# A change to a kernel

A Trainium2 kernel in Tile. Each change is traced through the code before it is run; then its result is given, and at the end why.

## The inputs

From the reference program:

~~~python
D_MODEL = 1024
BATCH = 1
SEQ = 512
DEPTH = 2
GRID_W = 64
CTX_LEN = 256
EPS = 1e-6
NEG_INF = -1e30
ROPE_THETA = 10000.0
Q_BLOCK = 128
DA_HEADS = 4
DA_HEAD_DIM = 64
DA_QK_WIDTH = DA_HEADS * 2 * DA_HEAD_DIM
DA_V_WIDTH = DA_HEADS * 2 * DA_HEAD_DIM
ROPE_AXIS = DA_HEAD_DIM // 2
ROPE_HALF = ROPE_AXIS // 2
SG_CHUNK = 128
SG_GROUPS = 4
SG_WIDTH = 512
SG_GROUP_DIM = SG_WIDTH // SG_GROUPS
NA_HEADS = 8
NA_HEAD_DIM = 64
NA_WIDTH = NA_HEADS * NA_HEAD_DIM
NA_ROWS_MAX = 8
NA_COLS = 16
N_BRANCH = 3
BRANCH_WIDTH = 512
OFF_KA = 0
OFF_VA = OFF_KA + DA_QK_WIDTH
OFF_KC = OFF_VA + DA_V_WIDTH
OFF_VC = OFF_KC + NA_WIDTH
KV_COLS = OFF_VC + NA_WIDTH
OFF_QA = KV_COLS
OFF_QC = OFF_QA + DA_QK_WIDTH
OFF_ZB = OFF_QC + NA_WIDTH
OFF_GATE = OFF_ZB + 2 * SG_WIDTH
IN_COLS = OFF_GATE + N_BRANCH * D_MODEL
N_GROUPS = 4
EXPERTS_PER_GROUP = 8
N_EXPERTS = N_GROUPS * EXPERTS_PER_GROUP
TOP_K = 2
D_EXPERT = 512
MOE_BLOCK = 128
~~~

The reference program's inputs, by name, type and shape:

~~~text
x: float32 [1, 512, 1024]
c: float32 [1, 1024]
ctx: float32 [1, 256, 1024]
c_ctx: float32 [1024]
w_ada: float32 [2, 1024, 6144]
b_ada: float32 [2, 6144]
g_norm_mix: float32 [2, 1024]
g_norm_ffn: float32 [2, 1024]
w_in: float32 [2, 1024, 7168]
da_lambda: float32 [2, 4, 64]
da_subln_g: float32 [2, 128]
sg_ln_g: float32 [2, 512]
sg_ln_b: float32 [2, 512]
sg_w: float32 [2, 4, 128, 128]
sg_b: float32 [2, 4, 128]
na_rpb: float32 [2, 8, 15, 31]
w_branch: float32 [2, 3, 512, 1024]
w_out: float32 [2, 1024, 1024]
moe_w_group: float32 [2, 1024, 4]
moe_b_group: float32 [2, 4]
moe_w_router: float32 [2, 1024, 32]
moe_b_router: float32 [2, 32]
moe_w_gate: float32 [2, 32, 1024, 512]
moe_w_up: float32 [2, 32, 1024, 512]
moe_w_down: float32 [2, 32, 512, 1024]
g_final: float32 [1024]
~~~

## The kernel

This version passes the check below. Parts that the changes do not touch are left out, as marked.

~~~python
import math
from contextlib import ExitStack
import numpy as np
import concourse.bass as bass
import concourse.tile as tile
from concourse import mybir
from concourse.bass import ds
from concourse._compat import with_exitstack
# ... lines 9 to 14 stand in the diff
AX = mybir.AxisListType
PSUM = bass.MemoryType.PSUM
DRAM = bass.MemoryType.DRAM
D = 1024
KC = 8
TL = 512
TC = 256
T0 = TL + TC
# ... lines 23 to 30 stand in the diff
    def __init__(self, lift=None, **rings):
        self.ops, self.rings, self.lift = [], rings, lift or {}
    def step(self, segs, fn, after=(), take=(), give=(), kind=None, turn=0):
        ways = segs if isinstance(segs, list) else [segs]
        self.ops.append((ways, fn, [x for x in after if x is not None], take, give, (kind, turn)))
        return len(self.ops) - 1
    def run(self):
        n = len(self.ops)
        weight, left, follow = [0.0] * n, [len(op[2]) for op in self.ops], [[] for _ in range(n)]
        for i in reversed(range(n)):
            weight[i] += min(sum(c + 0.2 for _, c in w) for w in self.ops[i][0])
            for j in self.ops[i][2]:
                follow[j].append(i)
                weight[j] = max(weight[j], weight[i])
        for i in range(n):
            kind, turn = self.ops[i][5]
            weight[i] += self.lift.get(kind, 0.0) + turn * self.lift.get("turn", 0.0)
# ... lines 48 to 50 left out
        while todo:
            ready = []
            for i in todo:
                ways, fn, after, take, give, kind = self.ops[i]
                t0 = max([0.0] + [end[j] + 0.15 for j in after])
                for r in take:
                    k = len(taken[r]) - self.rings[r]
                    if k >= 0:
                        t0 = max(t0, given.get((r, taken[r][k]), 1e9))
# ... lines 60 to 88 left out
            for j in follow[i]:
                left[j] -= 1
                if not left[j]:
                    todo.append(j)
        assert len(end) == n
@with_exitstack
def backbone(ctx: ExitStack, tc: tile.TileContext, a, out, dbg=None):
    nc = tc.nc
    dbg = dbg or {}
    V, S, G, PE, SP = nc.vector, nc.scalar, nc.gpsimd, nc.tensor, nc.sync
    const = ctx.enter_context(tc.tile_pool(name="const", bufs=1, reuse_waits="tile"))
    big = ctx.enter_context(tc.tile_pool(name="big", bufs=1, reuse_waits="tile"))
    dram = ctx.enter_context(tc.tile_pool(name="dram", bufs=1, space=DRAM))
    ctx.enter_context(tc.manual_schedule())
    def bt(slot, shape, dt, name):
        return big.tile(shape, dt, tag=f"b{slot}", name=name)
    jp = bt(4, [128, 128], F32, "jp")
    G.iota(jp, pattern=[[1, 128]], base=0, channel_multiplier=-1, allow_small_or_imprecise_dtypes=True)
    ident = const.tile([128, 128], F32, name="ident")
    V.tensor_scalar(ident, jp, 0.0, None, op0=ALU.is_equal)
    tri = const.tile([128, 128], BF, name="tri")
    V.tensor_scalar(tri, jp, 0.0, None, op0=ALU.is_gt)
    onesb = const.tile([128, 128], BF, name="onesb")
    V.memset(onesb, 1.0)
    epst = const.tile([128, 1], F32, name="epst")
    V.memset(epst, EPS)
    mhalf = const.tile([128, 1], F32, name="mhalf")
    V.memset(mhalf, -0.5)
    pidx = const.tile([128, 1], F32, name="pidx")
# ... lines 118 to 127 stand in the diff
    V.memset(cpad, 0.0)
    S.activation(cpad[:, :, 0:2], cvec, AF.Silu)
    vecs = const.tile([128, 4, KC], F32, name="vecs")
    SP.dma_start(vecs, a["gvec"])
    bada = const.tile([128, 2, 48], F32, name="bada")
    SP.dma_start(bada, a["b_ada"])
    gsub = const.tile([128, 2], F32, name="gsub")
    SP.dma_start(gsub, a["gsub"])
    lamv = bt(2, [128, 2, 4, 64], F32, "lamv")
    SP.dma_start(lamv, a["lam"].rearrange("(o l) f d -> o l f d", o=1).to_broadcast([128, 2, 4, 64]))
    rbias = const.tile([128, 2, 36], F32, name="rbias")
    SP.dma_start(rbias, a["rbias"].rearrange("(o l) e -> o l e", o=1).to_broadcast([128, 2, 36]))
    modT = [const.tile([128, 2, 48], F32, name=f"mod{l}") for l in range(2)]
    V.memset(modT[1], 0.0)
    nlam = const.tile([128, 2], F32, name="nlam")
    gpost = const.tile([128, 2], F32, name="gpost")
    lt = bt(3, [128, 2, 2, 64], F32, "lt")
    ls = const.tile([128, 2, 2], F32, name="ls")
    for l in range(2):
        li = 0.8 - 0.6 * math.exp(-0.3 * l)
        for i in range(2):
            V.tensor_mul(lt[:, l, i, :], lamv[:, l, 2 * i, :], lamv[:, l, 2 * i + 1, :])
        V.reduce_sum(ls[:, l, :], lt[:, l], axis=AX.X)
# ... lines 151 to 154 left out
    hnext = dram.tile([TL, D], F32, name="hnext")
# ... lines 156 to 160 left out
    yb = [dram.tile([2 * (T0, TL)[l], D], F32, name=f"yb{l}") for l in range(2)]
    def split(hi, lo, x, eng=None):
        S.copy(hi, x)
        (eng or V).tensor_sub(lo, x, hi.bitcast(F32))
    def rownorm(pool, x, o, more=None):
        if more is None:
            more = pool.tile([128, 3], F32, tag="rn", name="rn", bufs=4)
# ... lines 168 to 182 left out
    def row_bc(t, src, eng=None):
        (eng or SP).dma_start(t, src.rearrange("(o d) -> o d", o=1).to_broadcast([128, D]))
    SV, SH, SL = (0, 1), (2, 3), (4, 5)
    SIDE = (("left", "right"), ("right", "left"))
    def mixer(l, comb):
        last = l == 1
        TT = TL if last else T0
        NT = TT // 128
        st = ExitStack()
        wp = st.enter_context(tc.tile_pool(name=f"w{l}", bufs=3, side=SIDE[l][0], reuse_waits="tile"))
        pps = ExitStack()
        pp = pps.enter_context(tc.tile_pool(name=f"pp{l}", bufs=1, space=PSUM, reuse_waits="tile"))
        nms = ExitStack()
        nm = nms.enter_context(tc.tile_pool(name=f"nm{l}", bufs=1, side=SIDE[l][0], reuse_waits="tile"))
        nps = nms.enter_context(tc.tile_pool(name=f"np{l}", bufs=1, space=PSUM, reuse_waits="tile"))
        mod = modT[l]
        plan = []
# ... lines 200 to 216 left out
        raw, ready, at, pool2, gone = {}, {}, {"n": 0}, {}, set()
# ... lines 218 to 221 left out
        def pump(most=2):
# ... lines 223 to 227 left out
            for i, j in sorted(todo)[:most]:
                k = seq[i]
                src = a["w_" + k[0]][l, k[1]]
                raw[i] = wp.tile([128, KC, 256], F32, tag=f"wr{j}", name="wr", bufs=1)
                SP.dma_start(raw[i], src)
        def wsplit(i, most=2, way=0):
# ... lines 234 to 259 left out
        ns = 1 if last else 2
# ... lines 261 to 311 left out
            ps = nps.tile([128, 512], F32, tag="nt", name="nt", bufs=4)
# ... lines 313 to 324 left out
        def proj_w(w, sub, lo, n, tag="pj"):
# ... lines 326 to 391 left out
        def first_units(comb):
            wv = Weave(nt=4, t=4, pj=2)
            ps_, ts_, ws, pj = {}, {}, {}, {}
            loads, got = {}, {}
            def turn(nt, g):
                ps = ps_[nt, g] = nps.tile([128, 512], F32, tag="nt", name="nt", bufs=4)
# ... lines 398 to 416 left out
            def high(nt, g):
                t, hi, _ = part(nt, g)
                V.tensor_copy(hi, t)
            def low(nt, g, way):
                t, hi, lo = part(nt, g)
# ... lines 422 to 436 left out
            wait = {x: wv.step(((f"dma{i}", 2.0),), lambda: None, [i]) for x, i in loads.items()}
# ... lines 438 to 486 left out
        p1 = p1s.enter_context(tc.tile_pool(name=f"p1{l}", bufs=1, side="left", reuse_waits="tile"))
        T_pool = pps.enter_context(tc.tile_pool(name=f"tp{l}", bufs=1, space=PSUM, reuse_waits="tile"))
        s_pool = pps.enter_context(ExitStack())
        SP_ = {"da": s_pool.enter_context(tc.tile_pool(name=f"sp{l}", bufs=1, space=PSUM, reuse_waits="tile"))}
        Q = [p1.tile([128, 2, 2, TT], F32R, name="Q0")]
        p1.tile([128, TL], F32, tag="sc", name="sc", bufs=4)
        Q.append(p1.tile([128, 2, 2, TT], F32R, name="Q1"))
# ... lines 494 to 507 left out
        def one(eng, cost, fn, after=(), **kw):
            return wv.step(((eng, cost),), fn, after, **kw)
        def pick(ways, fn, after=(), **kw):
            return wv.step([((e, c),) for e, c in ways], lambda w=0: fn(ways[w][0]), after, **kw)
        eng_of = {A_: S, V_: V, G_: G}
        def copy(e, o, i):
            (S.copy if e == A_ else eng_of[e].tensor_copy)(o, i)
        held_e = [one("none", 0.0, lambda: None, take=("E",)) for _ in range(3)]
        cut, used = {}, {}
        def half(i, h):
            c = slice(4 * h, 4 * h + 4)
            return ready[i][0][:, c], ready[i][1][:, c], raw[i][:, c]
        def wcopy(i, h, e):
# ... lines 521 to 523 left out
            hi, _, x = half(i, h)
            copy(e, hi, x)
        def wsub(i, h, e):
            hi, lo, x = half(i, h)
# ... lines 528 to 531 left out
        def splits(i):
            got = [cut[i - 2][1][1] if i - 2 in cut else None]
            x = one("none", 0.0, lambda: None, got)
            got = one(f"dma{i}", 5.5 if got[0] is not None else 0.0, lambda: None, [x])
            cut[i] = []
            prev = cut[i - 1][1][1] if i - 1 in cut else None
            for h in range(2):
                x = pick(((A_, 0.95),), lambda e, h=h: wcopy(i, h, e), [got, prev] + (used.get(i - 2, []) if not h else []), kind='s')
                y = pick(((V_, 1.14), (G_, 2.3)), lambda e, h=h: wsub(i, h, e), [x, prev], kind='s')
                cut[i].append((x, y))
                prev = y
        def prod(i, nm, step_):
            def go(cost, chunks, what, after=()):
                box, x = {}, None
                n = KC // chunks
                for j in range(chunks):
                    k0 = j * n
# ... lines 549 to 559 left out
                    box["ps"] = pp.tile([128, 512], F32, tag="pj", name="pj", bufs=2)
# ... lines 561 to 568 left out
                    box["ps"] = pp.tile([128, 512], F32, tag="pj", name="pjx", bufs=2)
# ... lines 570 to 590 left out
        for nt in range(NT):
# ... lines 592 to 624 left out
            ps = box["ps"] = pp.tile([128, 512], F32, tag="pj", name="sgp", bufs=2)
# ... lines 626 to 652 left out
        def vdrain(nm, u, nt, box, e):
# ... lines 654 to 656 left out
        def values(i, nm):
# ... lines 658 to 660 left out
            for nt in range(6):
                box, f, x = go(2.56, 2, nt, sps if nm == "va" else ())
                x = pick(((A_, 0.26), (V_, 0.34)), lambda e, nt=nt, box=box: vdrain(nm, u, nt, box, e), after=
# ... lines 664 to 680 left out
        def pair(i, n):
# ... lines 682 to 769 left out
        before = {}
# ... lines 771 to 773 left out
        def da_unit(h, qb):
            lat = qb < 4
            nk = T0 if lat else TC
            k0 = 0 if lat else TL
# ... lines 778 to 807 left out
            def TE(i0, i1):
                tr = t["tr", i0] = T_pool.tile([128, 512], F32, tag="tr", name="tr", bufs=2)
# ... lines 810 to 886 left out
        def na_unit(hp, j, ob):
# ... lines 888 to 926 left out
            def TE(m):
                tr = t["tr", m] = T_pool.tile([128, 512], F32, tag="tr", name="tr", bufs=2)
# ... lines 929 to 934 left out
            def AV():
# ... lines 936 to 939 left out
                for b, (c, _, vts) in enumerate(blocks):
                    cc = c if lat else slice(b * 128, (b + 1) * 128)
# ... lines 942 to 992 left out
        def to_na():
            s_pool.close()
            SP_["na"] = s_pool.enter_context(tc.tile_pool(name=f"sn{l}", bufs=1, space=PSUM, reuse_waits="tile"))
# ... lines 996 to 1035 left out
        p2 = p2s.enter_context(tc.tile_pool(name=f"p2{l}", bufs=1, side="left", reuse_waits="tile"))
        pp = p2s.enter_context(tc.tile_pool(name=f"pq{l}", bufs=1, space=PSUM, reuse_waits="tile"))
        ad["jk"] = lambda s, d: p2.tile(s, d, tag="jk", name="jk", bufs=1)
        ad["mt"] = lambda s: p2.tile(s, F32, tag=f"mr{s[0]}", name="mr", bufs=1)
        ad["pt"] = lambda: pp.tile([128, 512], F32, tag="pg", name="mrp", bufs=4)
        mt = None
# ... lines 1042 to 1044 left out
                ps = pp.tile([128, 512], F32, tag="pg", name="pg", bufs=4)
# ... lines 1046 to 1066 left out
        def msplit(k):
            hi, lo, x = mh[k // 4][:, k % 4, :TT], ml[k // 4][:, k % 4, :TT], mt[:, k, :TT]
            S.copy(hi, x)
            (G if k in (2, 4, 6) else V).tensor_sub(lo, x, hi.bitcast(F32))
        for bi, i in enumerate((1, 0, 2)):
# ... lines 1072 to 1080 left out
            for cp in range(4):
# ... lines 1082 to 1088 left out
                bh = p2.tile([128, 4, 256], F32R, tag="bh", name="bh", bufs=2)
                bl = p2.tile([128, 4, 256], F32R, tag="bl", name="bl", bufs=2)
                split(bh, bl, br)
                for sub in range(2):
# ... lines 1093 to 1096 left out
                    if mt is None:
                        mt = p2.tile([128, KC, TT], F32, name="mt")
# ... lines 1099 to 1128 left out
        wo = ts.enter_context(tc.tile_pool(name=f"wo{l}", bufs=1, side="left", reuse_waits="tile"))
        pool2["p"] = wo
        rp = ts.enter_context(tc.tile_pool(name=f"r{l}", bufs=1, side="left", reuse_waits="tile"))
        rqs = ExitStack()
        rq = rqs.enter_context(tc.tile_pool(name=f"rq{l}", bufs=1, space=PSUM, reuse_waits="tile"))
        pp = ts.enter_context(tc.tile_pool(name=f"rps{l}", bufs=1, space=PSUM, reuse_waits="tile"))
        hs = [bt(i, [128, 3, D], F32, "hr") for i in SV]
        rw = rp.tile([128, KC, 36], F32, name="rw")
        route = Router(l, NT, rq)
# ... lines 1138 to 1143 left out
        for nt in range(NT):
# ... lines 1145 to 1153 left out
        def post(n, nt, ps):
# ... lines 1155 to 1157 left out
            st_ = st8[nt]
# ... lines 1159 to 1175 left out
        def turn_(nt):
            x = xnr.pop(nt)
            xt = xts[nt] = rp.tile([128, KC, 128], F32, tag="xt", name="xt", bufs=1)
            for g in range(2):
                tr = pp.tile([128, 512], F32, tag="tr", name="tr", bufs=2)
# ... lines 1181 to 1184 left out
        def logits(nt):
            xt = xts.pop(nt)
            for k in range(KC):
                PE.matmul(route.lps[:, nt, :], xt[:, k, :], rw[:, k, :], start=(k == 0), stop=(k == KC - 1))
        for n in range(2):
            w = outs(n) if n else wout
            def part(nt, ps, ks):
                c = slice(nt * 128, nt * 128 + 128)
                for k in ks:
# ... lines 1194 to 1197 left out
                    PE.matmul(ps, xk(mh, k, c), rl, start=False, stop=False)
                    PE.matmul(ps, xk(ml, k, c), rh, start=False, stop=(k == KC - 1))
            def pout():
                return pp.tile([128, 512], F32, tag="po", name="po", bufs=2)
            if n == 0:
                pss = [pout(), pout()]
                for ks in (range(KC - 1), (KC - 1,)):
                    for nt in range(2):
                        part(nt, pss[nt], ks)
            for nt in range(NT):
# ... lines 1208 to 1211 left out
                else:
                    ps = pout()
                    part(nt, ps, range(KC))
                if n and nt:
                    logits(nt - 1)
                post(n, nt, ps)
        turn_(NT - 1)
        logits(NT - 1)
        ts.close()
        st.close()
        route.stack = rqs
        return hs, route
    class Carve:
        def __init__(self, t):
# ... lines 1226 to 1232 stand in the diff
            v = v if dt == F32 else v.bitcast(dt)[:, :n]
            d = "abcd"[:len(shape) - 1]
            return v.rearrange(f"p ({' '.join(d)}) -> p {' '.join(d)}", **{x: y for x, y in zip(d, shape[1:])})
    class Router:
# ... lines 1237 to 1250 stand in the diff
            V.tensor_tensor(eq, x, self.bc(mx, n), op=ALU.is_equal)
            V.tensor_mul(eq, eq, self.dsc[:, None, :n].to_broadcast([128, N, n]))
            km = self.rp.tile([128, N], F32, name=nm + "k")
            V.reduce_max(km, eq, axis=AX.X)
            V.tensor_tensor(eq, eq, self.bc(km, n), op=ALU.is_equal)
            return eq
        @staticmethod
# ... lines 1258 to 1281 stand in the diff
            def t_(shape, nm, dt=F32):
                return rp.tile([128] + shape, dt, name=nm)
            self.dsc = t_([8], "dsc")
            V.tensor_scalar(self.dsc, io128[:, 0:8], -1.0, 8.0, op0=ALU.mult, op1=ALU.add)
            lg = t_([NT, 36], "lg")
            V.tensor_add(lg, self.lps, rbias[:, l:l + 1, :].to_broadcast([128, NT, 36]))
            glog = lg[:, :, 0:4]
            gmx = t_([NT], "gmx")
            V.reduce_max(gmx, glog, axis=AX.X)
            goh = self.first(glog, gmx, 4, "g")
            es4 = t_([NT, 4, 8], "es4")
            gb = goh.rearrange("p t (g o) -> p t g o", o=1).to_broadcast([128, NT, 4, 8])
            V.tensor_mul(es4, lg[:, :, 4:36].rearrange("p t (g e) -> p t g e", g=4), gb)
            es = t_([NT, 8], "es")
            V.tensor_reduce(es, es4.rearrange("p t g e -> p t e g"), axis=AX.X, op=ALU.add)
            tmx = []
            for k in range(2):
                mx = t_([NT], f"mx{k}")
                V.reduce_max(mx, es, axis=AX.X)
                oh = self.first(es, mx, 8, f"t{k}")
                if k == 0:
                    V.scalar_tensor_tensor(es, oh, NEG, es, op0=ALU.mult, op1=ALU.add)
                V.tensor_mul(self.OH[:, k].rearrange("p t (g e) -> p t g e", g=4), gb,
                             oh.rearrange("p t (o e) -> p t o e", o=1).to_broadcast([128, NT, 4, 8]))
                tmx.append(mx)
            OHs = t_([NT, NE], "ohs", BF)
            V.tensor_add(OHs, self.OH[:, 0], self.OH[:, 1])
            for nt in range(NT):
                for n2 in range(nt):
                    PE.matmul(self.pos_ps[:, nt, :], onesb, OHs[:, n2, :], start=(n2 == 0), stop=False)
# ... lines 1312 to 1327 stand in the diff
            dd = t_([NT], "dd")
            V.tensor_sub(dd, tmx[1], tmx[0])
            S.activation(dd, dd, AF.Exp)
            gw = t_([NT], "gw")
            V.reduce_sum(gw, ge, axis=AX.X)
            den = t_([NT], "den")
            V.scalar_tensor_tensor(den, dd, 1.0, gw, op0=ALU.add, op1=ALU.mult)
# ... lines 1335 to 1357 stand in the diff
            cur = 0
            for sft in (1, 2, 4, 8, 16):
                V.tensor_copy(end[:, 1 - cur, :sft], end[:, cur, :sft])
                V.tensor_add(end[:, 1 - cur, sft:], end[:, cur, sft:], end[:, cur, :NE - sft])
                cur = 1 - cur
            endc = end[:, cur]
            yield
            base = t_([NE], "base")
            V.tensor_sub(base, endc, ex)
            cmp = t_([nov, NE], "cmp")
            V.tensor_tensor(cmp, endc[:, None, :].to_broadcast([128, nov, NE]), bc(io128[:, 0:nov], NE), op=ALU.is_le)
# ... lines 1369 to 1561 stand in the diff
                SP.dma_start(nxt[u], a["w_in"][1, u])
        grow = p.tile([128, 2, D], F32, tag="ex", name="grow", bufs=2)
        for s in range((NT + 3) // 4):
            row_bc(grow[:, s, :], rows(l, 3)[s])
        if last:
            gfin = p.tile([128, D], F32, tag="ex", name="gfin", bufs=2)
# ... lines 1568 to 1585 stand in the diff
        def hrow(nt):
            return hs[nt // 3][:, nt % 3, :] if nt < 4 else hc[:, nt - 4, :]
        class Combine:
            def __init__(self):
                self.rn, self.dg, self.done = {}, {}, set()
                self.nxt = [] if last else nxt
            def load(self, nt):
                t = raw_tile("en" if nt in (3, 4) else "ew")
# ... lines 1594 to 1600 stand in the diff
                S.activation(y[:, 1, :], y[:, 1, :], AF.Copy, scale=route.topw[:, 1, nt:nt + 1])
            def add(self, nt):
                if nt not in self.done:
                    self.pre(nt)
                y = y2[nt]
                V.scalar_tensor_tensor(y[:, 0, :], y[:, 0, :], route.topw[:, 0, nt:nt + 1], y[:, 1, :],
                                       op0=ALU.mult, op1=ALU.add)
                V.tensor_mul(y[:, 0, :], y[:, 0, :], grow[:, nt // 4, :])
            def resid(self, nt, way):
                (V, G)[way].tensor_add(hrow(nt), hrow(nt), y2[nt][:, 0, :])
            def square(self, nt):
                self.rn[nt] = p.tile([128, 3], F32, tag="rn", name="rn", bufs=6)
                S.activation(y2[nt][:, 1, :], hrow(nt), AF.Square, accum_out=self.rn[nt][:, 0:1])
            def root(self, nt):
                self.rn[nt] = rownorm(None, None, None, self.rn[nt])
            def diag(self, nt):
                self.dg[nt] = y2[nt][:, 0, :128]
                V.tensor_scalar_mul(self.dg[nt], ident, self.rn[nt])
            def h(self, nt):
                return hrow(nt)
            def final(self, nt):
                y = y2[nt][:, 0, :]
                V.scalar_tensor_tensor(y, hrow(nt), self.rn[nt], gfin, op0=ALU.mult, op1=ALU.mult)
                SP.dma_start(out[nt * 128:(nt + 1) * 128, :], y)
# ... lines 1625 to 1634 left out
    for nt in range(4):
# ... lines 1636 to 1648 left out
def _units():
    ka, va, kc, vc, qa, qc, zb, gt = 0, 512, 1024, 1536, 2048, 2560, 3072, 4096
# ... lines 1651 to 1662 left out
def _rope():
    t = np.arange(512)
    row = (t // 64).astype(np.float32)
    col = (t % 64).astype(np.float32)
# ... lines 1667 to 1676 left out
def _na_index():
# ... lines 1678 to 1680 left out
    for qo, ko in (((0, 1), (0, 7, 1, 2)), ((2, 3), (1, 2, 3, 4)), ((6, 7), (0, 7, 5, 6))):
# ... lines 1682 to 1684 left out
        dr = k[None, :, 0] - q[:, None, 0] + 7
# ... lines 1686 to 1688 left out
def arrays(i):
# ... lines 1690 to 1712 left out
    dr, dc, ok = _na_index()
# ... lines 1714 to 1741 left out
~~~

## The check

Each version is built for the chip and then run in the instruction-level simulator with its race detector on. The run must end, and the outputs must be finite and agree with the reference within bounds. A version can fail by a data race, a semaphore race, a deadlock, NaN or inf, wrong values, a read of memory that it has not written, or a refusal by the build. The simulator fills memory that was never written with NaN and refuses most reads of bytes that still belong to an earlier tile. Tile gives a tile its slot at its first write; tiles of one tag take their slots in the order in which the code first writes them, while other ready work may be reordered; a deadlock over slots is found when the kernel is built.

## Change 1, to the kernel above

~~~diff
--- before.py
+++ after.py
@@ -9,6 +9,7 @@
 F32 = mybir.dt.float32
 F32R = mybir.dt.float32r
 BF = mybir.dt.bfloat16
+F16 = mybir.dt.float16
 I32 = mybir.dt.int32
 AF = mybir.ActivationFunctionType
 ALU = mybir.AluOpType
@@ -23,8 +24,11 @@
 EPS = 1e-6
 NEG = -1e30
 NE = 32
-C = 96
-NOV = (15, 10)
+C = 128
+SOLO = (8, 6)
+NST = 2
+NOV = (23, 15)
+FIRST = 262144.0
 OOB = 1.0e6
 SWAP = [i ^ 16 for i in range(32)]
 class Weave:
@@ -118,10 +122,19 @@
     G.iota(pidx, pattern=[[0, 1]], base=0, channel_multiplier=1, allow_small_or_imprecise_dtypes=True)
     io128 = const.tile([128, 128], F32, name="io128")
     G.iota(io128, pattern=[[1, 128]], base=0, channel_multiplier=0, allow_small_or_imprecise_dtypes=True)
-    num1 = const.tile([128, 2, 6], F32, name="num1")
-    G.iota(num1, pattern=[[1, 2], [2, 6]], base=1, channel_multiplier=0, allow_small_or_imprecise_dtypes=True)
-    num2 = const.tile([128, 2, 6], F32, name="num2")
-    G.iota(num2, pattern=[[0, 2], [1, 6]], base=1, channel_multiplier=0, allow_small_or_imprecise_dtypes=True)
+    tokn = []
+    for n in (T0 // 128, TL // 128):
+        tokn.append(const.tile([128, 2, n], F32, name=f"tokn{n}"))
+        G.iota(tokn[-1], pattern=[[n * 128, 2], [128, n]], base=1, channel_multiplier=1,
+               allow_small_or_imprecise_dtypes=True)
+    krow = const.tile([128, NE], F32, name="krow")
+    V.tensor_scalar(krow, io128[:, :NE], -1.0, float(NE - 1), op0=ALU.mult, op1=ALU.add)
+    V.tensor_scalar_add(krow[:, :NST], krow[:, :NST], FIRST)
+    kcol = const.tile([128, 1], F32, name="kcol")
+    V.tensor_scalar(kcol, pidx, -1.0, float(NE - 1), op0=ALU.mult, op1=ALU.add)
+    V.tensor_scalar_add(kcol[:NST], kcol[:NST], FIRST)
+    ecol = const.tile([128, 1], BF, name="ecol")
+    V.tensor_copy(ecol, pidx)
     cvec = const.tile([128, KC, 2], F32, name="cvec")
     SP.dma_start(cvec, a["cond"])
     cpad = bt(5, [128, KC, 32], F32, "cpad")
@@ -1226,7 +1239,7 @@
             self.t, self.o = t, 0
         def tile(self, shape, dt, name=None):
             n = int(np.prod(shape[1:]))
-            w = (n + 1) // 2 if dt == BF else n
+            w = (n + 1) // 2 if dt in (BF, F16) else n
             v = self.t[:shape[0], self.o:self.o + w]
             self.o += w
             assert self.o <= self.t.shape[1]
@@ -1237,14 +1250,21 @@
         def __init__(self, l, NT, rq):
             self.l, self.NT, self.rq = l, NT, rq
             self.lps = rq.tile([128, NT, 36], F32, tag="l", name="lps")
-            pi = rq.tile([128, (NT + 4) * NE], F32, name="pps").rearrange("p (t e) -> p t e", e=NE)
-            self.pos_ps, self.ips = pi[:, :NT + 1], pi[:, NT + 1:]
+            pi = rq.tile([128, (NT + 5) * NE], F32, name="pps").rearrange("p (t e) -> p t e", e=NE)
+            self.pos_ps, self.ips, self.rank_ps, self.erow_ps, self.cc = (
+                pi[:, :NT + 1], pi[:, NT + 1], pi[:, NT + 2], pi[:1, NT + 3], pi[:NE, NT + 4, 0:1])
             self.OH = const.tile([128, 2, 6, NE], BF, name="OH")[:, :, :NT, :]
             self.pk = const.tile([128, 2, 6], F32, name="pk")[:, :, :NT]
+            self.d = const.tile([128, 2, 6], F32, name="past")[:, :, :NT]
             self.cnt = const.tile([128, NE], F32, name="cnt")
+            self.rank = const.tile([128, NE], F32, name="rank")
+            self.eid = const.tile([1, NE], I32, name="eid")
             self.topw = const.tile([128, 2, 6], F32, name="topw")[:, :, :NT]
-            self.gi = const.tile([C, NE], I32, name="gi")
-            self.si = const.tile([C, NE], I32, name="si")
+            self.H = SOLO[l]
+            self.P = (NE - self.H) // 2
+            self.ns = self.H + self.P
+            self.gi = const.tile([C, SOLO[0] + (NE - SOLO[1]) // 2], I32, name="gi")[:, :self.ns]
+            self.si = const.tile([C, SOLO[0] + (NE - SOLO[1]) // 2], I32, name="si")[:, :self.ns]
         def first(self, x, mx, n, nm):
             N = self.NT
             eq = self.rp.tile([128, N, n], F32, name=nm + "e")
@@ -1258,24 +1278,25 @@
         def bc(x, n):
             N = x.shape[1]
             return x.rearrange("p (t o) -> p t o", o=1).to_broadcast([128, N, n])
-        def slots(self, rp, oh, pk, out):
-            NT, n = self.NT, oh.shape[3]
-            bo = rp.tile([128, 3, 2, NT, n], BF, name=f"bo{n}")
-            V.tensor_scalar(bo[:, 0], oh, pidx, None, op0=ALU.mult)
-            for j, c in ((1, num1), (2, num2)):
+        def over(self, x, n):
+            return x.rearrange("p k (t o) -> p k t o", o=1).to_broadcast([128, 2, self.NT, n])
+        def along(self, n):
+            return io128[:, None, None, :n].to_broadcast([128, 2, self.NT, n])
+        def column(self, rp, col, n, nm):
+            oh = rp.tile([128, 2, self.NT, n], F16, name=nm)
+            V.tensor_tensor(oh, self.along(n), self.over(col, n), op=ALU.is_equal)
+            V.tensor_mul(oh, oh, self.over(tokn[self.l], n))
+            return oh
+        def fill(self, po, oh, out, n, pair=None):
+            parts = [(out[:, :n], slice(0, 128), slice(0, n))]
+            if pair:
+                parts.append((out[64:128, pair[0]], slice(0, 64), pair[1]))
+            i, m = 0, len(parts) * 2 * self.NT
+            for o, sl, cl in parts:
                 for k in range(2):
-                    V.tensor_mul(bo[:, j, k], oh[:, k], self.bc(c[:, k, :NT], n))
-                yield
-            pk = pk()
-            po = [rp.tile([128, NT, C], BF, name=f"po{n}{k}") for k in range(2)]
-            for k in range(2):
-                V.tensor_tensor(po[k], io128[:, None, :C].to_broadcast([128, NT, C]), self.bc(pk[:, k], C),
-                                op=ALU.is_equal)
-            yield
-            for k in range(2):
-                for nt in range(NT):
-                    PE.matmul(out[:C], po[k][:, nt, :], bo[:, :, k, nt, :], start=(k == 0 and nt == 0),
-                              stop=(k == 1 and nt == NT - 1))
+                    for nt in range(self.NT):
+                        PE.matmul(o, po[:, k, nt, sl], oh[:, k, nt, cl], start=(i == 0), stop=(i == m - 1))
+                        i += 1
         def choose(self):
             l, NT, bc = self.l, self.NT, self.bc
             self.rp = rp = Carve(bt(SL[1], [128, 3072], F32, "route"))
@@ -1312,16 +1333,37 @@
                 PE.matmul(self.pos_ps[:, nt, :], tri, OHs[:, nt, :], start=(nt == 0), stop=True)
             for nt in range(NT):
                 PE.matmul(self.pos_ps[:, NT, :], onesb, OHs[:, nt, :], start=(nt == 0), stop=(nt == NT - 1))
-            def pk():
-                tmp = t_([2, NT, NE], "tmp")
-                for k in range(2):
-                    V.tensor_mul(tmp[:, k], self.pos_ps[:, :NT], self.OH[:, k])
-                V.reduce_sum(self.pk, tmp, axis=AX.X)
-                return self.pk
-            for _ in self.slots(rp, self.OH, pk, self.ips):
-                pass
-            self.index(rp, self.ips, NE, self.gi, self.si)
+            for nt in range(NT):
+                PE.matmul(self.cc, OHs[:, nt, :], onesb[:, 0:1], start=(nt == 0), stop=(nt == NT - 1))
+            keyc, keyr, rk = t_([1], "keyc")[:NE], t_([NE], "keyr")[:NE], t_([1], "rk")[:NE]
+            V.scalar_tensor_tensor(keyc, self.cc, float(NE), kcol[:NE], op0=ALU.mult, op1=ALU.add)
+            V.scalar_tensor_tensor(keyr, self.pos_ps[:NE, NT, :], float(NE), krow[:NE], op0=ALU.mult, op1=ALU.add)
+            V.tensor_scalar(keyr, keyr, keyc, None, op0=ALU.is_gt)
+            V.reduce_sum(rk, keyr, axis=AX.X)
+            perm, dr = t_([NE], "perm", BF)[:NE], t_([NE], "dr", BF)[:NE]
+            V.tensor_scalar(dr, ident[:NE, :NE], rk, None, op0=ALU.mult)
+            V.tensor_scalar(perm, io128[:NE, :NE], rk, None, op0=ALU.is_equal)
+            PE.matmul(self.rank_ps, onesb[:NE, :], dr, start=True, stop=True)
+            PE.matmul(self.erow_ps, ecol[:NE, 0:1], perm, start=True, stop=True)
+            V.tensor_copy(self.eid, self.erow_ps)
+            tmp = t_([2, NT, NE], "tmp")
+            V.tensor_mul(tmp, self.OH, self.pos_ps[:, None, :NT, :].to_broadcast([128, 2, NT, NE]))
+            V.reduce_sum(self.pk, tmp, axis=AX.X)
+            po = t_([2, NT, C], "po", F16)
+            V.tensor_tensor(po, self.along(C), self.over(self.pk, C), op=ALU.is_equal)
+            r = t_([2, NT], "r")
+            V.tensor_mul(tmp, self.OH, self.rank_ps[:, None, None, :].to_broadcast([128, 2, NT, NE]))
+            V.reduce_sum(r, tmp, axis=AX.X)
+            v = t_([2, NT], "v")
+            V.tensor_scalar(v, r, float(self.H), -64.0, op0=ALU.is_lt, op1=ALU.mult)
+            V.tensor_add(self.d, self.pk, v)
+            V.tensor_scalar(v, self.d, 64.0, 99.0, op0=ALU.is_ge, op1=ALU.mult)
+            V.tensor_add(r, r, v)
+            oh = self.column(rp, r, NE, "oh")
+            self.fill(po, oh, self.ips, self.ns, (slice(self.H, self.ns), slice(self.ns, NE)))
+            self.index(rp, self.ips, self.ns, self.gi, self.si)
             V.tensor_copy(self.cnt, self.pos_ps[:, NT, :])
+            V.tensor_copy(self.rank, self.rank_ps)
             ge = t_([NT, 4], "ge")
             V.tensor_sub(ge, glog, bc(gmx, 4))
             S.activation(ge, ge, AF.Exp)
@@ -1335,23 +1377,26 @@
             V.reciprocal(self.topw[:, 0], den)
             V.tensor_mul(self.topw[:, 1], self.topw[:, 0], dd)
         def index(self, rp, ps, n, gi, si):
-            emp = rp.tile([C, n], F32, name=f"emp{n}")
-            V.tensor_scalar(emp, ps[:C, 2, :], 0.0, OOB, op0=ALU.is_equal, op1=ALU.mult)
-            num = rp.tile([C, 3, n], F32, name=f"num{n}")
-            V.tensor_copy(num, ps[:C])
-            V.scalar_tensor_tensor(emp, num[:, 0, :], -128.0, emp, op0=ALU.add, op1=ALU.add)
-            V.scalar_tensor_tensor(gi, num[:, 2, :], 128.0, emp, op0=ALU.mult, op1=ALU.add)
-            V.scalar_tensor_tensor(si, num[:, 1, :], 128.0, emp, op0=ALU.mult, op1=ALU.add)
+            ps = ps[:, :n]
+            emp, num = rp.tile([C, n], F32, name=f"emp{n}"), rp.tile([C, n], F32, name=f"num{n}")
+            V.tensor_scalar(emp, ps, 0.0, OOB, op0=ALU.is_equal, op1=ALU.mult)
+            V.scalar_tensor_tensor(num, ps, -1.0, emp, op0=ALU.add, op1=ALU.add)
+            V.tensor_scalar(emp, ps, self.NT * 128 + 0.5, -128.0 * self.NT, op0=ALU.is_gt, op1=ALU.mult)
+            V.tensor_add(gi, num, emp)
+            V.tensor_copy(si, num)
         def further(self, rp):
             l, NT, bc = self.l, self.NT, self.bc
             nov = NOV[l]
             cnt = self.cnt
+            most = -(-(NT * 128 - 64) // C)
             def t_(shape, nm, dt=F32):
                 return rp.tile([128] + shape, dt, name=nm)
-            ex = t_([NE], "ex")
-            V.tensor_scalar(ex, cnt, float(C), None, op0=ALU.is_gt)
-            for i in range(2, -(-NT * 128 // C)):
-                V.scalar_tensor_tensor(ex, cnt, float(C * i), ex, op0=ALU.is_gt, op1=ALU.add)
+            past, ex = t_([NE], "past"), t_([NE], "ex")
+            V.tensor_scalar(past, self.rank, float(self.H), -64.0, op0=ALU.is_lt, op1=ALU.mult)
+            V.scalar_tensor_tensor(past, cnt, -64.0, past, op0=ALU.add, op1=ALU.add)
+            V.tensor_scalar(ex, past, 0.0, None, op0=ALU.is_gt)
+            for i in range(1, most):
+                V.scalar_tensor_tensor(ex, past, float(C * i), ex, op0=ALU.is_gt, op1=ALU.add)
             yield
             end = t_([2, NE], "end")
             V.tensor_copy(end[:, 0], ex)
@@ -1369,193 +1414,198 @@
             ebf = t_([nov], "ebf")
             V.reduce_sum(ebf, cmp, axis=AX.X)
             V.tensor_scalar_min(ebf, ebf, float(NE - 1))
-            self.ebi = const.tile([128, 15], I32, name="ebi")[:, :nov]
+            self.ebi = const.tile([128, NOV[0]], I32, name="ebi")[:, :nov]
             V.tensor_copy(self.ebi, ebf)
             self.novi = const.tile([128, 1], I32, name="novi")
             V.tensor_copy(self.novi, endc[:, NE - 1:NE])
             yield
-            ips = self.rq.tile([128, 3, nov], F32, tag="l", name="ips2")
-            tmp = t_([NT, NE], "tmp2")
-            pk = self.pk
-            bk = t_([2, NT], "bk")
-            for k in range(2):
-                V.tensor_mul(tmp, self.OH[:, k], base[:, None, :].to_broadcast([128, NT, NE]))
-                V.reduce_sum(bk[:, k], tmp, axis=AX.X)
+            ips = self.rq.tile([128, nov], F32, tag="l", name="ips2")
+            tmp, bk, qk, d = t_([2, NT, NE], "tmp2"), t_([2, NT], "bk"), t_([2, NT], "qk"), self.d
+            V.tensor_mul(tmp, self.OH, base[:, None, None, :].to_broadcast([128, 2, NT, NE]))
+            V.reduce_sum(bk, tmp, axis=AX.X)
             yield
-            qk = t_([2, NT], "qk")
-            V.tensor_scalar(qk, pk, float(C), None, op0=ALU.is_ge)
-            for i in range(2, -(-NT * 128 // C)):
-                V.scalar_tensor_tensor(qk, pk, float(C * i), qk, op0=ALU.is_ge, op1=ALU.add)
-            V.scalar_tensor_tensor(pk, qk, float(-C), pk, op0=ALU.mult, op1=ALU.add)
+            V.tensor_scalar_add(d, d, -64.0)
+            V.tensor_scalar(qk, d, 0.0, None, op0=ALU.is_ge)
+            for i in range(1, most):
+                V.scalar_tensor_tensor(qk, d, float(C * i), qk, op0=ALU.is_ge, op1=ALU.add)
+            V.scalar_tensor_tensor(d, qk, float(-C), d, op0=ALU.mult, op1=ALU.add)
+            V.tensor_scalar_add(d, d, float(C))
             yield
             V.tensor_add(bk, bk, qk)
-            V.tensor_scalar(qk, qk, 0.0, float(nov + 1), op0=ALU.is_equal, op1=ALU.mult)
+            V.tensor_scalar(qk, qk, 0.0, 99.0, op0=ALU.is_equal, op1=ALU.mult)
             V.scalar_tensor_tensor(bk, bk, -1.0, qk, op0=ALU.add, op1=ALU.subtract)
-            oh = t_([2, NT, nov], "ov")
-            for k in range(2):
-                V.tensor_tensor(oh[:, k], io128[:, None, 0:nov].to_broadcast([128, NT, nov]), bc(bk[:, k], nov),
-                                op=ALU.is_equal)
+            oh = self.column(rp, bk, nov, "ov")
             yield
-            yield from self.slots(rp, oh, lambda: pk, ips)
+            po = t_([2, NT, C], "po2", F16)
+            V.tensor_tensor(po, self.along(C), self.over(d, C), op=ALU.is_equal)
             yield
-            self.gv = const.tile([C, 15], I32, name="gv")[:, :nov]
-            self.sv = const.tile([C, 15], I32, name="sv")[:, :nov]
+            self.fill(po, oh, ips, nov)
+            yield
+            self.gv = const.tile([C, NOV[0]], I32, name="gv")[:, :nov]
+            self.sv = const.tile([C, NOV[0]], I32, name="sv")[:, :nov]
             self.index(rp, ips, nov, self.gv, self.sv)
     def moe(l, hs, route):
         last = l == 1
         TT = TL if last else T0
         NT = TT // 128
         gi, si = route.gi, route.si
-        NRAW, LA = 7, 3
+        RP, RE = 7, 8
+        NRAW = RP + RE
         ms, es_ = ExitStack(), ExitStack()
         p = ms.enter_context(tc.tile_pool(name=f"m{l}", bufs=1, side=SIDE[l][0], reuse_waits="tile"))
         ep = es_.enter_context(tc.tile_pool(name=f"e{l}", bufs=1, side=SIDE[l][1], reuse_waits="tile"))
-        fp = es_.enter_context(tc.tile_pool(name=f"f{l}", bufs=1, side=SIDE[l][1], reuse_waits="tile"))
         pp = es_.enter_context(tc.tile_pool(name=f"eps{l}", bufs=1, space=PSUM, reuse_waits="tile"))
         wview = [a[n][l].rearrange("e (p k) f -> e p k f", p=128) for n in ("w_gate", "w_up", "w_down")]
         KK = (8, 8, 4)
+        H, P, ns = route.H, route.P, route.ns
         def raw_tile(tag):
-            return p.tile([128, 2048], F32, tag=tag, name=tag, bufs=NRAW - 4 if tag == "ew" else 2)
+            return p.tile([128, 2048], F32, tag=tag, name=tag, bufs=RP - 4 if tag == "ew" else 2)
+        def ring(i):
+            if i < RP:
+                return raw_tile("ew" if i < RP - 4 else "en" if i < RP - 2 else "ex")
+            return ep.tile([128, 2048], F32, tag="er", name="er", bufs=RE)
         class Stream:
-            def __init__(self, units, dyn):
-                self.units, self.dyn = units, dyn
-                self.nraw = NRAW - 4 if dyn else NRAW
-                self.raw, self.par = {}, {}
-                self.nl = self.ns = self.nu = 0
+            def __init__(self, units, regs=None):
+                self.units, self.regs = units, regs
+                self.room = NRAW if regs is None else RE
+                self.raw = {}
+                self.nl = self.nu = 0
+            def expert(self, x):
+                if self.regs is not None:
+                    return ds(self.regs[x], 1)
+                if x < NST:
+                    return slice(x, x + 1)
+                if x not in places:
+                    places[x] = SP.value_load(route.eid[0:1, x:x + 1], min_val=0, max_val=NE - 1)
+                return ds(places[x], 1)
             def loads(self, upto):
                 while self.nl < min(upto, len(self.units)):
-                    e, mat, half = self.units[self.nl]
+                    x, mat, half = self.units[self.nl]
                     kk = KK[mat] // 2
-                    i = 0 if self.dyn else self.nl % NRAW
-                    t = raw_tile("ew" if i < NRAW - 4 else "en" if i < NRAW - 2 else "ex")
-                    src = wview[mat][ds(e, 1) if self.dyn else slice(e, e + 1), :, half * kk:(half + 1) * kk, :]
+                    t = ring(self.nl % NRAW if self.regs is None else RP)
+                    src = wview[mat][self.expert(x), :, half * kk:(half + 1) * kk, :]
                     SP.dma_start(t.rearrange("p (k f) -> p k f", k=kk), src.rearrange("o p k f -> (o p) k f"))
-                    self.raw[self.nl] = (t, kk)
+                    self.raw[self.nl] = t.rearrange("p (k f) -> p k f", k=kk)
                     self.nl += 1
-            def splits(self, upto, eng=None):
-                while self.ns < min(upto, len(self.units)):
-                    self.loads(self.ns + 1)
-                    t, kk = self.raw.pop(self.ns)
-                    h = ep.tile([128, 2048], F32R, tag="eh", name="eh", bufs=LA + 1)
-                    lo = ep.tile([128, 2048], F32R, tag="el", name="el", bufs=LA + 1)
-                    S.copy(h, t)
-                    (eng or V).tensor_sub(lo, t, h.bitcast(F32))
-                    self.par[self.ns] = (h.rearrange("p (k f) -> p k f", k=kk), lo.rearrange("p (k f) -> p k f", k=kk))
-                    self.ns += 1
-                    self.loads(self.ns + self.nraw)
             def get(self, *want):
                 i = self.nu
-                assert self.units[i][1:] == want
+                assert self.units[i] == want, (self.units[i], want)
                 self.nu += 1
-                self.splits(i + 1)
-                w = self.par.pop(i)
-                return w
+                self.loads(i + 1)
+                return self.raw.pop(i)
             def ahead(self):
-                self.splits(self.nu + LA)
-        def order(es):
-            r = []
-            for x, e in enumerate(es):
-                r += [(e, 0, 0), (e, 1, 0), (e, 0, 1), (e, 1, 1)]
-                if x:
-                    r += [(es[x - 1], 2, 0), (es[x - 1], 2, 1)]
-            return r + [(es[-1], 2, 0), (es[-1], 2, 1)]
+                self.loads(self.nu + self.room)
+        def members(j):
+            return (j,) if j < H else (j, j + P)
+        def order(steps):
+            def downs(m):
+                return [(x, 2, half) for half in range(2) for x in m]
+            r, prev = [], ()
+            for m in steps:
+                r += [(x, mat, half) for half in range(2) for mat in range(2) for x in m]
+                r += downs(prev)
+                prev = m
+            return r + downs(prev)
+        plan = list(range(NST))
+        solo, pair = list(range(NST, H)), list(range(H, ns))
+        for i in range(len(pair)):
+            plan.append(pair[i])
+            if (i + 1) * len(solo) // len(pair) > i * len(solo) // len(pair):
+                plan.append(solo[(i + 1) * len(solo) // len(pair) - 1])
+        assert sorted(plan) == list(range(ns))
+        places = {}
         b0, b1 = [bt(i, [128, 3072], F32, "mx") for i in SH]
-        xg = [b0[:C, i * D:(i + 1) * D] for i in range(2)]
-        yo_ = [b0[:C, 2 * D:3 * D], b1[:C, 0:D]]
-        sl_ = [b1[:C, D + i * 512:D + i * 512 + 512] for i in range(2)]
-        hd_ = [b1[:C, 2 * D + i * 512:2 * D + i * 512 + 512] for i in range(2)]
-        st_ = Stream(order(list(range(NE))), False)
-        st_.loads(NRAW)
-        st_.splits(1)
-        st_.splits(3, G)
-        route.choose()
-        bh, bl = [bt(i, [128, 3072], F32R, "mt") for i in SL]
-        xth, xtl = [[b[:, i * D:i * D + KC * C].rearrange("p (a b) -> p a b", a=KC) for i in range(2)] for b in (bh, bl)]
-        hth, htl = [[b[:, 2 * D + i * 512:2 * D + i * 512 + 4 * C].rearrange("p (a b) -> p a b", a=4) for i in range(2)]
-                    for b in (bh, bl)]
-        tn = {"x": 0, "h": 0}
+        xg = [b0[:, i * D:(i + 1) * D] for i in range(2)]
+        yo_ = [b0[:, 2 * D:3 * D], b1[:, 0:D]]
+        sl_ = [b1[:, D + i * 512:D + i * 512 + 512] for i in range(2)]
+        hd_ = [b1[:, 2 * D + i * 512:2 * D + i * 512 + 512] for i in range(2)]
         for x in xg:
             G.memset(x, 0.0)
+        st_ = Stream(order([members(j) for j in plan]))
+        st_.loads(6 * NST)
+        route.choose()
+        st_.loads(NRAW)
+        bh = bt(SL[0], [128, 3072], F32, "mt")
+        xt_ = [bh[:, i * D:i * D + D].rearrange("p (a b) -> p a b", a=KC) for i in range(2)]
+        ht_ = [bh[:, 2 * D + i * 512:2 * D + i * 512 + 512].rearrange("p (a b) -> p a b", a=4) for i in range(2)]
+        tn = {"x": 0, "h": 0}
+        HALVES = (slice(0, 64), slice(64, 128))
         def gather(t, idx):
             G.indirect_dma_start(out=t, out_offset=None, in_=xs[l],
                                  in_offset=bass.IndirectOffsetOnAxis(ap=idx, axis=0),
                                  bounds_check=TT - 1, oob_is_err=False)
         def xpose(t):
-            hi, lo = xth[tn["x"] % 2], xtl[tn["x"] % 2]
+            xt = xt_[tn["x"] % 2]
             tn["x"] += 1
             for g in range(2):
                 tr = pp.tile([128, 512], F32, tag="tr", name="tr", bufs=2)
                 for i in range(4):
-                    PE.transpose(tr[:, i * C:(i + 1) * C], t[:, 4 * g + i::8], ident[:C, :C])
-                s = slice(4 * g, 4 * g + 4)
-                split(hi[:, s].rearrange("p a b -> p (a b)"), lo[:, s].rearrange("p a b -> p (a b)"), tr[:, :4 * C])
-            return hi, lo
-        def gateup(x, st_, i, mid=None):
-            hi, lo = x
+                    PE.transpose(tr[:, i * C:(i + 1) * C], t[:, 4 * g + i::8], ident)
+                (V.tensor_copy, S.copy)[g](xt[:, 4 * g:4 * g + 4].rearrange("p a b -> p (a b)"), tr)
+            return xt
+        def product(ps, lt, ws, k0, n, kk, c=slice(None)):
+            for k in range(n):
+                for i, w in enumerate(ws):
+                    r = slice(None) if len(ws) == 1 else HALVES[i]
+                    pos = {} if len(ws) == 1 else {"tile_position": (0, 64 * i)}
+                    PE.matmul(ps[r], lt[:, k0 + k, r], w[:, k, c], start=(k0 + k == 0), stop=(k0 + k == kk - 1), **pos)
+        def gateup(x, st_, m, i, mid=None):
             pg = pp.tile([128, 512], F32, tag="g", name="pg", bufs=1)
             pu = pp.tile([128, 512], F32, tag="u", name="pu", bufs=1)
             for half in range(2):
                 for mat, ps in ((0, pg), (1, pu)):
-                    w = st_.get(mat, half)
-                    for k in range(4):
-                        kc = 4 * half + k
-                        PE.matmul(ps[:C], hi[:, kc, :], w[0][:, k, :], start=(kc == 0), stop=False)
-                        PE.matmul(ps[:C], hi[:, kc, :], w[1][:, k, :], start=False, stop=False)
-                        PE.matmul(ps[:C], lo[:, kc, :], w[0][:, k, :], start=False, stop=(kc == 7))
+                    product(ps, x, [st_.get(y, mat, half) for y in m], 4 * half, 4, KC)
                     st_.ahead()
                 if half == 0 and mid is not None:
                     mid()
             sl, hd = sl_[i % 2], hd_[i % 2]
-            S.activation(sl, pg[:C], AF.Silu)
-            V.tensor_mul(hd, sl, pu[:C])
+            S.activation(sl, pg, AF.Silu)
+            V.tensor_mul(hd, sl, pu)
             return hd
         def hpose(hd):
             tr = pp.tile([128, 512], F32, tag="tr", name="trh", bufs=2)
             for i in range(4):
-                PE.transpose(tr[:, i * C:(i + 1) * C], hd[:, i::4], ident[:C, :C])
-            hi, lo = hth[tn["h"] % 2], htl[tn["h"] % 2]
+                PE.transpose(tr[:, i * C:(i + 1) * C], hd[:, i::4], ident)
+            ht = ht_[tn["h"] % 2]
             tn["h"] += 1
-            split(hi.rearrange("p a b -> p (a b)"), lo.rearrange("p a b -> p (a b)"), tr[:, :4 * C])
-            return hi, lo
-        def down(hh, st_, i, idx):
-            hi, lo = hh
+            V.tensor_copy(ht.rearrange("p a b -> p (a b)"), tr)
+            return ht
+        def down(ht, st_, m, i, idx):
             pd = pp.tile([128, 1024], F32, tag="d", name="pd", bufs=1)
             for half in range(2):
-                w = st_.get(2, half)
+                ws = [st_.get(y, 2, half) for y in m]
                 for o in range(2):
                     c = slice(o * 512, o * 512 + 512)
-                    for k in range(2):
-                        f = 2 * half + k
-                        PE.matmul(pd[:C, c], hi[:, f, :], w[0][:, k, c], start=(f == 0), stop=False)
-                        PE.matmul(pd[:C, c], hi[:, f, :], w[1][:, k, c], start=False, stop=False)
-                        PE.matmul(pd[:C, c], lo[:, f, :], w[0][:, k, c], start=False, stop=(f == 3))
+                    product(pd[:, c], ht, ws, 2 * half, 2, 4, c)
                 st_.ahead()
             y = yo_[i % 2]
-            for o in range(2):
-                c = slice(o * 512, o * 512 + 512)
-                S.copy(y[:, c], pd[:C, c])
+            S.copy(y[:, :512], pd[:, :512])
+            V.tensor_copy(y[:, 512:], pd[:, 512:])
             G.indirect_dma_start(out=yb[l], out_offset=bass.IndirectOffsetOnAxis(ap=idx, axis=0), in_=y,
                                  in_offset=None, bounds_check=2 * TT - 1, oob_is_err=False)
         gather(xg[0], gi[:, 0:1])
         x = xpose(xg[0])
-        gather(xg[1], gi[:, 1:2])
+        gather(xg[1], gi[:, plan[1]:plan[1] + 1])
         hd = None
-        more = route.further(fp)
-        for e in range(NE):
+        more = route.further(Carve(bt(SL[1], [128, 3072], F32, "route2")))
+        for i, j in enumerate(plan):
             box = {}
             def mid():
-                if e:
+                if i:
                     box["hh"] = hpose(hd)
-            nhd = gateup(x, st_, e, mid)
-            if e + 1 < NE:
-                x = xpose(xg[(e + 1) % 2])
-                if e + 2 < NE:
-                    gather(xg[e % 2], gi[:, e + 2:e + 3])
-            if e:
-                down(box["hh"], st_, e - 1, si[:, e - 1:e])
+            nhd = gateup(x, st_, members(j), i, mid)
+            if i + 1 < ns:
+                x = xpose(xg[(i + 1) % 2])
+                if i + 2 < ns:
+                    n = plan[i + 2]
+                    gather(xg[i % 2], gi[:, n:n + 1])
+            if i:
+                n = plan[i - 1]
+                down(box["hh"], st_, members(n), i - 1, si[:, n:n + 1])
             hd = nhd
-            if e >= 1:
+            if i >= 1:
                 next(more, None)
+        assert next(more, 0) == 0
         if not last:
             nxt = [raw_tile("en").rearrange("p (k c) -> p k c", k=KC) for _ in range(2)]
             for u in range(2):
@@ -1568,18 +1618,18 @@
             row_bc(gfin, a["g_final"])
         else:
             hc = p.tile([128, 2, D], F32, tag="ex", name="hc", bufs=2)
-        down(hpose(hd), st_, NE - 1, si[:, NE - 1:NE])
+        n = plan[-1]
+        down(hpose(hd), st_, members(n), ns - 1, si[:, n:n + 1])
         nb = nc.values_load(route.novi[0:1, 0:1], min_val=0, max_val=NOV[l])
         with tc.For_i(0, nb, 1) as b:
             er = SP.value_load(route.ebi[0:1, ds(b, 1)], min_val=0, max_val=NE - 1)
-            ii = fp.tile([C, 2], I32, name="ii")
+            ii = ep.tile([C, 2], I32, name="ii")
             V.tensor_copy(ii[:, 0:1], route.gv[:, ds(b, 1)])
             V.tensor_copy(ii[:, 1:2], route.sv[:, ds(b, 1)])
             gather(xg[0], ii[:, 0:1])
-            s1 = Stream(order([er]), True)
-            s1.loads(s1.nraw)
-            s1.splits(LA)
-            down(hpose(gateup(xpose(xg[0]), s1, 0)), s1, 0, ii[:, 1:2])
+            s1 = Stream(order([(0,)]), [er])
+            s1.loads(s1.room)
+            down(hpose(gateup(xpose(xg[0]), s1, (0,), 0)), s1, (0,), 0, ii[:, 1:2])
         es_.close()
         route.stack.close()
         y2 = {}
@@ -1594,7 +1644,7 @@
                 y2[nt] = t.rearrange("p (k d) -> p k d", k=2)
                 if nt == 4:
                     SP.dma_start(hc, hctx.rearrange("(k p) d -> p k d", k=2))
-                SP.dma_start(y2[nt], yb[l][2 * nt * 128:2 * (nt + 1) * 128, :].rearrange("(k p) d -> p k d", k=2))
+                SP.dma_start(y2[nt], yb[l].rearrange("(k n p) d -> n p k d", k=2, p=128)[nt])
             def pre(self, nt):
                 y = y2[nt]
                 self.done.add(nt)
~~~

### Trace

1. Hunks in order.
 - Constants: F16 is added; C 96→128, SOLO (8, 6), NST 2, NOV (23, 15), FIRST 262144.
 - Setup: `num1/num2` give way to `tokn`, `krow`, `kcol`, `ecol`.
 - Carve: F16 counts as two bytes.
 - Router `__init__`: bank `pps` gains `rank_ps`, `erow_ps`, `cc`; new const tiles `past`, `rank`, `eid`; `gi`/`si` have ns columns.
 - `slots` becomes `over/along/column/fill`.
 - `choose`: experts are ranked, `eid` is written, and `fill` runs with paired halves.
 - `index`, `further`: new numbering and overflow past 64 or 128.
 - `moe`: raw fp32 weights without splits, a ring of 15 (7 in `p`, 8 in `er`), a `Stream` with register-held experts, pairs on column tiles 0 and 64, a new loop body.
 - `load`: `yb` is read as (k n p).

2. Numbering. `tokn` holds k·T + 128·nt + p + 1, at most 1536 for layer 0. F16 holds integers exactly to 2048, and each slot receives one token. `si = ps - 1` is k·T + token; `gi` subtracts T when ps > T + 0.5. `"(k n p) d -> n p k d"` reads row k·T + 128·nt + p. The two agree. An empty slot gives 999999, above both bounds checks. This closes.

3. Bank `pps`. (6 + 5)·32 = 352 fp32 = 1408 bytes, inside one 2 KiB bank. The Trainium skill's PSUM page says that a start clears the bits over the whole bank for the written quadrants, but leaves data. Are two groups open at once? The order is pos groups, cnt, cc, rank, erow, then `fill`, each ended before the next begins. In `fill` only i = 0 has start, over all 128 partitions and ns columns; the second part adds into rows 64:128, columns H:ns, whose bits the first part set. This closes for the values.

4. Pair layout. For l = 0: H = 8, P = 12, ns = 20; rank 8+j shares column 8+j with rank 20+j. For r < 8, v = -64 and d = pk - 64; d ≥ 64 means pk ≥ 128, so r gains 99 and leaves the table. For r ≥ 8 the limit is pk ≥ 64. A token of rank 20+j with pk < 64 is placed by `po[:, k, nt, 0:64]` into rows 64:128. `product` uses `HALVES[1]` for member 1, so rows 64:128 meet that member's weights. This agrees.

5. Rank keys. `keyc` is 32·cc + 31 - e, plus 262144 for e < 2; `keyr` is the same over columns. All values are below 2^24, so exact and distinct. Experts 0 and 1 hold ranks 0 and 1, but in which order? The same FIRST is added to both, so with cnt1 > cnt0 expert 1 gets rank 0. `if x < NST: return slice(x, x + 1)` treats rank 0 as expert 0. Whenever cnt1 > cnt0 in either layer, tokens of experts 0 and 1 get each other's weights. This depends on the drawn inputs: a possible fault of values.

6. `eid`. `PE.matmul(self.erow_ps, ecol[:NE, 0:1], perm, ...)` gives row r = the expert of rank r, and `V.tensor_copy(self.eid, self.erow_ps)` in `choose` is its only write; `__init__` only makes the tile. Its reader is `SP.value_load(route.eid[0:1, x:x + 1], ...)` in `Stream.expert`, for x ≥ 2.

7. Can a load before `choose` reach x ≥ 2? The lines are
 `st_ = Stream(order([members(j) for j in plan]))`, `st_.loads(6 * NST)`, `route.choose()`.
 6·NST = 12, so units 0 to 11 are loaded before `choose`. The question is whether the first 12 units belong to experts 0 and 1 only.
 `plan` for l = 0 begins [0, 1]; the loop then appends `pair[0]` = 8 first. At i = 0 it tests 1·6 // 12 = 0 > 0, false, so no solo is added yet. plan[2] = 8 and members(8) = (8, 20).
 `order` by hand:
 - step (0,): units 0-3 are (0,0,0), (0,1,0), (0,0,1), (0,1,1); `downs(())` adds nothing.
 - step (1,): units 4-7 are expert 1's gate and up; `downs((0,))` adds units 8 and 9: (0,2,0), (0,2,1).
 - step (8, 20): units 10 and 11 are (8,0,0), (20,0,0), with six more to unit 17; only then does `downs((1,))` come, at units 18 and 19.
 So only 10 units precede the first ranked expert, since expert 1's two down halves are delayed behind the next step.

8. Following units 10 and 11. In `loads`, `while self.nl < min(upto, len(self.units))` runs with nl = 10 and 11 under upto = 12. `self.expert(8)`: regs is None, 8 ≥ NST, 8 not in `places`, so `value_load(route.eid[0:1, 8:9])` is issued; likewise `[0:1, 20:21]`. Does anything stop this earlier? Both ring indices, 10 and 11, are below NRAW = 15, so no slot limit applies, and the loop has no other guard.

9. Could a dependency place that read after the write? The read stands in the code before `choose`, so the later `tensor_copy` is at most a write after a read; no producer for the read exists in layer 0. Could older data serve? `eid` is a const tile; in layer 0 nothing has written it under any name. Its register would also be cached in `places[8]` and `places[20]` and used for all six loads of each of those experts, so even a tolerated read would fetch the wrong weights. The fault is certain and independent of the routing.

10. Layer 1 repeats it: H = 6, P = 13, ns = 19; plan[2] = 6 with members (6, 19), again at units 10 and 11.

11. Remaining places, briefly. Ring order: loads go to 15 tiles in turn, and `ahead` sets upto = nu + 15, so a tile is reused only after its unit was taken and its matmuls written. `get` order for a pair is (half, mat, member), matching `order`; `downs` iterates half then member, matching `down`.

12. Column tiles: `ps[64:128]` with `(0, 64)` names the output's own start partition, as the Trainium skill's TensorE page requires. The two starts clear different quadrants of the bank, so the halves do not clear each other's bits.

13. `further`: it has nine `yield`s, and `next(more, None)` is called ns - 1 = 19 or 18 times, so the generator ends and the assert holds. `route2` takes the SL[1] slot after `choose` has used it.

14. `xg`: `G.memset` now precedes `choose`, in slots of SH, apart from `route` in SL[1]. The first gather follows, so rows skipped by the bounds check hold zeros. This closes.

15. Weighing. The swap of ranks 0 and 1 in step 5 depends on the counts and would show only at the end. The `eid` read of steps 7 to 9 comes first, in layer 0, on every schedule: memory that nothing has written is read into an address register. The forecast is a failure as a read of never-written memory; a refusal of that read already at build time is the lesser alternative.

Verdict before the run: it reads memory that it has not written, or goes out of bounds (chance of passing: 4 in 100).

### Result

The version read memory that it had not written, or went out of bounds.

~~~text
RuntimeError: Attempt to read data for sbuf tensor eid_7437 (id: 596) accessed memory that's uninitialized
~~~

## Why change 1 failed

Another version passed the same check. Against the failing version:

~~~diff
--- before.py
+++ after.py
@@ -129,10 +129,10 @@
                allow_small_or_imprecise_dtypes=True)
     krow = const.tile([128, NE], F32, name="krow")
     V.tensor_scalar(krow, io128[:, :NE], -1.0, float(NE - 1), op0=ALU.mult, op1=ALU.add)
-    V.tensor_scalar_add(krow[:, :NST], krow[:, :NST], FIRST)
+    V.tensor_scalar_mul(krow[:, :NST], krow[:, :NST], FIRST)
     kcol = const.tile([128, 1], F32, name="kcol")
     V.tensor_scalar(kcol, pidx, -1.0, float(NE - 1), op0=ALU.mult, op1=ALU.add)
-    V.tensor_scalar_add(kcol[:NST], kcol[:NST], FIRST)
+    V.tensor_scalar_mul(kcol[:NST], kcol[:NST], FIRST)
     ecol = const.tile([128, 1], BF, name="ecol")
     V.tensor_copy(ecol, pidx)
     cvec = const.tile([128, KC, 2], F32, name="cvec")
@@ -1288,15 +1288,11 @@
             V.tensor_mul(oh, oh, self.over(tokn[self.l], n))
             return oh
         def fill(self, po, oh, out, n, pair=None):
-            parts = [(out[:, :n], slice(0, 128), slice(0, n))]
-            if pair:
-                parts.append((out[64:128, pair[0]], slice(0, 64), pair[1]))
-            i, m = 0, len(parts) * 2 * self.NT
-            for o, sl, cl in parts:
-                for k in range(2):
-                    for nt in range(self.NT):
-                        PE.matmul(o, po[:, k, nt, sl], oh[:, k, nt, cl], start=(i == 0), stop=(i == m - 1))
-                        i += 1
+            up = [(out[:, :n], k, nt, slice(0, 128), slice(0, n)) for k in range(2) for nt in range(self.NT)]
+            low = [(out[64:128, pair[0]], k, nt, slice(0, 64), pair[1]) for _, k, nt, _, _ in up] if pair else []
+            parts = up[:1] + low + up[1:]
+            for i, (o, k, nt, sl, cl) in enumerate(parts):
+                PE.matmul(o, po[:, k, nt, sl], oh[:, k, nt, cl], start=(i == 0), stop=(i == len(parts) - 1))
         def choose(self):
             l, NT, bc = self.l, self.NT, self.bc
             self.rp = rp = Carve(bt(SL[1], [128, 3072], F32, "route"))
@@ -1522,7 +1518,7 @@
         for x in xg:
             G.memset(x, 0.0)
         st_ = Stream(order([members(j) for j in plan]))
-        st_.loads(6 * NST)
+        st_.loads(6 * NST - 2)
         route.choose()
         st_.loads(NRAW)
         bh = bt(SL[0], [128, 3072], F32, "mt")
~~~

`st_.loads(6 * NST)` asks for 12 units before `route.choose()`. `order` defers an expert's downs until after the next step's gate and up units, so the queue begins with four units of expert 0, four of expert 1 and two downs of expert 0: 10 in all. Since `plan[2]` is 8 with `members(8)` = (8, 20), units 10 and 11 are (8, 0, 0) and (20, 0, 0). For these `expert` issues `SP.value_load(route.eid[0:1, x:x + 1], ...)`. The only write of `eid`, `V.tensor_copy(self.eid, self.erow_ps)`, lies in `choose`, later in the code; program order makes it a write after the read. The message names `eid` as uninitialized.

`st_.loads(6 * NST - 2)` stops at 10, so each `value_load` follows the write. That cures it. In the passing kernel that preceded the change, the early loads used `slice(e, e + 1)`, which needs no routing result.

The rule, that a read needs an earlier write, comes from the message and the code. A chip would be harmed: `places` keeps the stale register for all six loads of each of those two experts, so weights of an arbitrary expert would be used (not run).

The trace in hindsight. Steps 7 to 9 decided it: 10 static units against 12 requested, and a read of `eid` with no earlier writer. The message confirms that cause.

Step 13 is false: "it has nine `yield`s"; `further` prints eight, and 19 or 18 calls still exhaust it.

Step 5's second fault is in the code but no run shows it. The passing version lacks it: multiplying gives 31·262144 = 8126464 and 30·262144 = 7864320, a gap of 262144 against at most 32·768 = 24576, still below 2^24. The passing version also reorders `fill`, so its pass does not test the order of the two parts in step 3, and it leaves steps 11 and 12 unsettled for the chip. Step 14's zeros hold only for the first gather into each `xg` buffer; rows skipped later keep data of an earlier gather. No step that decided rested on left-out lines.

To carry over. When a prefetch is issued ahead of the code that computes its dynamic indices, list the queue in its real interleaved order and count how many leading units need no index; a per-expert total such as 6·NST overcounts when downs are deferred.
